# A change to a kernel

A Trainium2 kernel in Tile for eight cores. Each change is traced through the code before it is run; then its result is given, and at the end why.

## The inputs

From the reference program:

~~~python
D_MODEL = 1024
BATCH = 1
SEQ = 512
DEPTH = 1
N_MIXERS = 2
EPS = 1e-6
POOL_WINDOWS = (2, 4, 8, 16)
POOL_GROUPS = 4
POOL_GC = D_MODEL // POOL_GROUPS
MLSTM_HEADS = 8
MLSTM_DV = D_MODEL // MLSTM_HEADS
MLSTM_DQK = MLSTM_DV // 2
QK_W = MLSTM_HEADS * MLSTM_DQK
V_W = MLSTM_HEADS * MLSTM_DV
IN_W = 2 * QK_W + 2 * V_W + 2 * MLSTM_HEADS
CONV_K = 4
CHUNK = 64
N_GROUPS = 4
EXPERTS_PER_GROUP = 4
N_EXPERTS = N_GROUPS * EXPERTS_PER_GROUP
TOP_K = 2
D_FF_EXPERT = D_MODEL // 2
N_POOL = (DEPTH + N_MIXERS - 1) // N_MIXERS
N_MLSTM = DEPTH // N_MIXERS
kernel_name = "hybrid_pool_mlstm_hmoe"
_drawn_inputs = setup_float32
def setup_float32(seed: int = 0) -> dict:
    key = jax.random.key(0)
    ks = jax.random.split(key, 20)
    D = D_MODEL
    f32 = jnp.float32
    nrm = lambda k, shape, s: jax.random.normal(k, shape, f32) * s
    b_f = (jnp.tile(jnp.linspace(3.0, 6.0, MLSTM_HEADS, dtype=f32)[None], (N_MLSTM, 1))
           + nrm(ks[8], (N_MLSTM, MLSTM_HEADS), 0.1))
    return {
        "x": nrm(ks[0], (BATCH, SEQ, D), 1.0),
        "mix_norm": 1.0 + nrm(ks[1], (DEPTH, D), 0.02),
        "pool_w": nrm(ks[2], (N_POOL, POOL_GROUPS, POOL_GC, POOL_GC), POOL_GC ** -0.5),
        "pool_scale": 1.0 + nrm(ks[3], (N_POOL, D), 0.02),
        "w_in": nrm(ks[4], (N_MLSTM, D, IN_W), D ** -0.5),
        "conv_w": nrm(ks[5], (N_MLSTM, CONV_K, 2 * QK_W), CONV_K ** -0.5),
        "conv_b": nrm(ks[6], (N_MLSTM, 2 * QK_W), 0.01),
        "gate_bias_i": nrm(ks[7], (N_MLSTM, MLSTM_HEADS), 0.01),
        "gate_bias_f": b_f,
        "head_norm": 1.0 + nrm(ks[9], (N_MLSTM, V_W), 0.02),
        "w_out": nrm(ks[10], (N_MLSTM, V_W, D), V_W ** -0.5),
        "ffn_norm": 1.0 + nrm(ks[11], (DEPTH, D), 0.02),
        "w_group_router": nrm(ks[12], (DEPTH, D, N_GROUPS), D ** -0.5),
        "b_group_router": nrm(ks[13], (DEPTH, N_GROUPS), 0.01),
        "w_expert_router": nrm(ks[14], (DEPTH, D, N_EXPERTS), D ** -0.5),
        "b_expert_router": nrm(ks[15], (DEPTH, N_EXPERTS), 0.01),
        "w_gate": nrm(ks[16], (DEPTH, N_EXPERTS, D, D_FF_EXPERT), D ** -0.5),
        "w_up": nrm(ks[17], (DEPTH, N_EXPERTS, D, D_FF_EXPERT), D ** -0.5),
        "w_down": nrm(ks[18], (DEPTH, N_EXPERTS, D_FF_EXPERT, D), D_FF_EXPERT ** -0.5),
        "final_norm": 1.0 + nrm(ks[19], (D,), 0.02),
    }
def setup_float32(seed=0):
    import zlib
    import numpy as np
    out = dict(_drawn_inputs(seed))
    spreads = {}
    factors = {'b_group_router': 7.232,
     'b_expert_router': 19.464,
     'final_norm': 8.014,
     'pool_scale': 3.102,
     'ffn_norm': 3.166}
    for name, (base, spread) in spreads.items():
        noise = np.random.default_rng([zlib.crc32(name.encode()), seed]).standard_normal(out[name].shape)
        drawn = base * np.exp(spread * noise) if base else spread * noise
        out[name] = __import__('jax').numpy.asarray(drawn.astype(out[name].dtype))
    for name, factor in factors.items():
        out[name] = (out[name] * factor).astype(out[name].dtype)
    return out
def setup_inputs():
    return {k: jnp.asarray(v).astype(jnp.bfloat16) for k, v in setup_float32(0).items()}
~~~

## The kernel

This version passes the check below.

~~~python
import numpy as np
from concourse import bass, mybir
from concourse.libnrt import PhysicalAddress, logical_to_physical_core_id
from concourse.kernels.custom_comms.operand import get_peer_info
ALL = ("core_a", "core_b", "hbm")
BF = mybir.dt.bfloat16
F32 = mybir.dt.float32
ALU = mybir.AluOpType
ACTF = mybir.ActivationFunctionType
AX = mybir.AxisListType
POOL = mybir.EngineType.Pool
G8 = [list(range(8))]
D = 1024
T = 512
WINDOWS = (2, 4, 8, 16)
E = 96
EPS = 1e-6
def input_shard_spec():
    return {
        "w_gate": (None, ALL, None, None),
        "w_up": (None, ALL, None, None),
        "w_down": (None, ALL, None, None),
    }
def _phys(arm, r):
    lg = arm.logical - arm.logical % 8 + r
    p = logical_to_physical_core_id(lg, arm.node_id_4, trn_type="TRN2")
    return PhysicalAddress.from_phys(p % 128, node_id=arm.node_id_4)
def _peer(arm, r):
    return get_peer_info(arm.pa, _phys(arm, r))
def _incs(arm, senders):
    return sum(
        bin(get_peer_info(_phys(arm, r), arm.pa).peer_dma_mask).count("1") for r in senders
    )
def _pool_matrix():
    b = np.zeros((2, 80, 4, 64), np.float32)
    for first in range(2):
        base = 0 if first == 0 else 64
        for gi, w in enumerate(WINDOWS):
            for t in range(64):
                cnt = min(base + t + 1, w)
                for dt in range(w):
                    src = t - dt
                    if src >= 0:
                        b[first, src, gi, t] += 1.0 / cnt
                    elif first == 1:
                        b[first, 80 + src, gi, t] += 1.0 / cnt
                b[first, t, gi, t] -= 1.0
    sel = np.zeros((2, 80, 64), np.float32)
    sel[0, 0:64] = np.eye(64)
    sel[1, 16:80] = np.eye(64)
    b = b.reshape(2, 80, 256)
    b[1] = np.concatenate([b[1, 64:80], b[1, 0:64]], 0)
    return np.concatenate([b, sel], 2).reshape(2 * 80, 320)
def _consts_bf():
    c = np.zeros((128, 608), np.float32)
    c[:, 0:128] = np.triu(np.ones((128, 128)), 1)
    c[:, 128:256] = 1.0
    c[:, 256:352] = np.arange(1, 97)[None, :]
    c[:, 352:608] = (np.arange(2)[:, None, None] * 16 + np.zeros((1, 8, 1)) + np.arange(1, 17)[None, None, :]).reshape(1, 256)
    return c
def kernel(tc, ins, outs):
    import ml_dtypes
    nc = tc.nc
    out = outs[0][0]
    V, A, P, PE = nc.vector, nc.scalar, nc.gpsimd, nc.tensor
    x = ins["x"][0]
    cbf_d = nc.inline_tensor(_consts_bf().astype(ml_dtypes.bfloat16), name="cbf_d")
    id_d = nc.inline_tensor(np.eye(128).astype(ml_dtypes.bfloat16), name="id_d")
    b_d = nc.inline_tensor(_pool_matrix(), name="b_d")
    pid = nc.sync.partition_id()
    vpid = nc.vector.partition_id()
    with tc.sbuf_pool(name="sb", bufs=1) as sb, tc.psum_pool(name="ps", bufs=1) as ps, tc.manual_schedule():
        def bank(i, shape, dt, name):
            return ps.tile(shape, dt, name=name, tag=f"b{i}")
        mhalf = sb.tile([128, 1], F32, name="mhalf")
        wz = sb.tile([128, 512], BF, name="wz")
        xts = sb.tile([128, 8, 128], BF, name="xts")
        dummy = sb.tile([1, 1], F32, name="dummy")
        V.memset(wz[:], 1.0)
        V.memset(mhalf[:], -0.5)
        V.memset(xts[:, :, 80:128], 0.0)
        dmb = [None]
        def warm(n, b=7):
            if not n:
                return
            if dmb[0] is None or dmb[0][0] != b:
                dmb[0] = (b, bank(b, [128, 512], F32, f"dmb{b}"))
            for _ in range(n):
                PE.matmul(dmb[0][1][:], lhsT=wz[:, 0:128], rhs=wz[:], start=True, stop=True)
        ident_t = sb.tile([128, 128], BF, name="ident")
        A.dma_start(ident_t[:], id_d[:, :])
        ident = ident_t[:]
        pw = [sb.tile([128, 4, 256], BF, name=f"pw{h}") for h in range(2)]
        def ld_pw(q, h):
            q.dma_start(pw[h][:], ins["pool_w"][0][2 * h:2 * h + 2].rearrange("g (k p) d -> p (g k) d", p=128))
        ld_pw(A, 0)
        A.activation(dummy[:], mhalf[0:1, :], ACTF.Exp)
        vecs = sb.tile([24, 128], BF, name="vecs")
        wre = sb.tile([8, 128, 16], BF, name="wre")
        wrg = sb.tile([8, 128, 4], BF, name="wrg")
        rb = sb.tile([64, 20], BF, name="rb")
        P.dma_start(vecs[0:8, :], ins["ffn_norm"][0].rearrange("(k p) -> k p", p=128))
        P.dma_start(vecs[8:16, :], ins["pool_scale"][0].rearrange("(k p) -> k p", p=128))
        P.dma_start(vecs[16:24, :], ins["mix_norm"][0].rearrange("(k p) -> k p", p=128))
        P.dma_start(wre[:], ins["w_expert_router"][0].rearrange("(k p) e -> k p e", p=128))
        P.dma_start(wrg[:], ins["w_group_router"][0].rearrange("(k p) e -> k p e", p=128))
        notfirst = (pid + 7) // 8
        xt = sb.tile([80, D], BF, name="xt")
        nc.sync.dma_start(xt[:], x[bass.ds((pid * 64 + 433 - notfirst * 16) % 433, 80), :])
        b_sb = sb.tile([80, 320], F32, name="b_sb")
        nc.sync.dma_start(b_sb[:], b_d[bass.ds(notfirst * 80, 80), :])
        ld_pw(nc.sync, 1)
        scb = sb.tile([128, D], BF, name="scb")
        nc.sync.dma_start(scb[:], ins["pool_scale"][0:1, :].to_broadcast([128, D]))
        cbf = sb.tile([128, 608], BF, name="cbf")
        nc.sync.dma_start(cbf[:], cbf_d[:, :])
        ffnb = sb.tile([64, D], BF, name="ffnb")
        nc.sync.dma_start(ffnb[:], ins["ffn_norm"][0:1, :].to_broadcast([64, D]))
        ustrict = cbf[:, 0:128]
        ones = cbf[:, 128:256]
        iotae = cbf[:, 256:352]
        iotas = cbf[:, 352:608]
        wg_d, wu_d, wd_d = ins["w_gate"][0], ins["w_up"][0], ins["w_down"][0]
        wg = [[sb.tile([128, 4, 512], BF, name=f"wg{e}{h}") for h in range(2)] for e in range(2)]
        wu = [[sb.tile([128, 4, 512], BF, name=f"wu{e}{h}") for h in range(2)] for e in range(2)]
        wd = [[sb.tile([128, 4, 512], BF, name=f"wd{e}{h}") for h in range(2)] for e in range(2)]
        def ldw(t, src):
            nc.sync.dma_start(t[:], src.rearrange("(k p) f -> p k f", p=128))
        def ldh(t, src, h):
            ldw(t[h], src[h * 512:(h + 1) * 512, :])
        ldh(wg[0], wg_d[0], 0)
        ldh(wg[0], wg_d[0], 1)
        ldh(wu[0], wu_d[0], 0)
        ldh(wu[0], wu_d[0], 1)
        ldh(wg[1], wg_d[1], 0)
        PIECES = ((0, 512), (512, 256), (768, 256))
        xin = [sb.tile([128, 2, 512], BF, name=f"xin{h}") for h in range(2)]
        win = sb.tile([128, 2, 16], BF, name="win")
        yret = [sb.tile([128, 2, n], BF, name=f"yret{o}") for o, n in PIECES]
        fin = [sb.tile([64, 8, 256], BF, name=f"fin{h}") for h in range(4)]
        def rsq(dst, a, b, n, c=EPS):
            P.tensor_scalar(dst, a, b, c, op0=ALU.add, op1=ALU.add)
            P.tensor_tensor(dst, dst, mhalf[0:n, :], op=ALU.pow)
        warm(6)
        junk = sb.tile([128, 512], BF, name="junk")
        junk2 = sb.tile([128, 512], BF, name="junk2")
        ssx = sb.tile([80, 2], F32, name="ssx")
        rx = sb.tile([80, 1], F32, name="rx")
        bp = sb.tile([80, 320], BF, name="bp")
        bpf = sb.tile([80, 256], F32, name="bpf")
        A.activation(junk[0:80, :], xt[:, 0:512], ACTF.Square, scale=1 / 32, accum_out=ssx[:, 0:1])
        V.scalar_tensor_tensor(junk2[0:80, :], xt[:, 512:1024], 1 / 1024, xt[:, 512:1024],
                               op0=ALU.mult, op1=ALU.mult, accum_out=ssx[:, 1:2])
        rsq(rx[:], ssx[:, 0:1], ssx[:, 1:2], 80)
        pwt = [sb.tile([128, 4, 256], BF, name=f"pwt{h}") for h in range(2)]
        pwp = [bank(1 + hh, [128, 4, 256], BF, f"pwp{hh}") for hh in range(2)]
        def tr_pw(hh):
            for gd in range(4):
                g2, dd = gd // 2, gd % 2
                for kk in range(2):
                    PE.transpose(pwp[hh][:, gd, kk * 128:(kk + 1) * 128],
                                 pw[hh][:, g2 * 2 + kk, dd * 128:(dd + 1) * 128], ident)
        tr_pw(0)
        vep = bank(3, [128, 3, 8], BF, "vep")
        PE.transpose(vep[:].rearrange("p a b -> p (a b)"), vecs[:], ident[0:24, 0:24])
        xtp = bank(0, [128, 8, 80], BF, "xtp")
        for k in range(8):
            PE.transpose(xtp[:, k, :], xt[:, k * 128:(k + 1) * 128], ident[0:80, 0:80])
        wrp = bank(6, [128, 20, 8], BF, "wrp")
        for e in range(16):
            PE.transpose(wrp[:, 4 + e, :], wre[:, :, e], ident[0:8, 0:8])
        for e in range(4):
            PE.transpose(wrp[:, e, :], wrg[:, :, e], ident[0:8, 0:8])
        tr_pw(1)
        warm(0)
        A.copy(pwt[0][:], pwp[0][:])
        vc = sb.tile([128, 3, 8], F32, name="vc")
        V.tensor_copy(bp[:, 256:320], b_sb[:, 256:320])
        V.tensor_copy(vc[:], vep[:])
        V.tensor_tensor(vc[:, 1, :], vc[:, 1, :], vc[:, 0, :], op=ALU.mult)
        mixc = vc[:, 2, :]
        w1v = sb.tile([128, 2, 8, 20], F32, name="w1v")
        whl = sb.tile([128, 2, 8, 40], BF, name="whl")
        for a in (1, 0):
            V.tensor_tensor(w1v[:, a], wrp[:].rearrange("p e k -> p k e"),
                            vc[:, a, :].unsqueeze(2).to_broadcast([128, 8, 20]), op=ALU.mult)
        V.tensor_scalar(bp[:, 0:256], b_sb[:, 0:256], rx[:], None, op0=ALU.mult)
        V.tensor_copy(whl[:, :, :, 0:20], w1v[:])
        V.tensor_tensor(whl[:, :, :, 20:40], w1v[:], whl[:, :, :, 0:20], op=ALU.subtract)
        A.copy(xts[:, :, 0:80], xtp[:])
        A.copy(pwt[1][:], pwp[1][:])
        A.activation(bpf[:], b_sb[:, 0:256], ACTF.Copy, scale=rx[:])
        pws = [sb.tile([128, 2, 2, 256], BF, name=f"pws{h}") for h in range(2)]
        scb4 = scb[:].rearrange("p (g d) -> p g d", g=4).unsqueeze(2).to_broadcast([128, 4, 2, 256])
        def mk_pws(eng, h):
            eng.tensor_tensor(pws[h][:], pw[h][:].rearrange("p (g k) d -> p g k d", k=2),
                              scb4[:, 2 * h:2 * h + 2], op=ALU.mult)
        mk_pws(P, 1)
        P.dma_start(rb[:, 0:4], ins["b_group_router"][0:1, :].to_broadcast([64, 4]))
        P.dma_start(rb[:, 4:20], ins["b_expert_router"][0:1, :].to_broadcast([64, 16]))
        ptp = bank(3, [128, 8, 64], F32, "ptp")
        for k in range(8):
            PE.matmul(ptp[:, k, :], lhsT=xt[:, k * 128:(k + 1) * 128],
                      rhs=bp[:, (k // 2) * 64:(k // 2 + 1) * 64], start=True, stop=True)
        pts = sb.tile([128, 8, 64], BF, name="pts")
        V.tensor_tensor(pts[:], ptp[:], mixc.unsqueeze(2).to_broadcast([128, 8, 64]), op=ALU.mult)
        mk_pws(V, 0)
        hps = [bank(4 + h, [64, 512], F32, f"hps{h}") for h in range(2)]
        for h in range(2):
            PE.matmul(hps[h][:], lhsT=bp[:, 256:320], rhs=xt[:, h * 512:(h + 1) * 512], start=True, stop=False)
        mps = bank(6, [128, 8, 20], F32, "mps")
        for g in range(4):
            for kk in range(2):
                n = 0
                for dd in range(2):
                    for w in range(2):
                        PE.matmul(mps[:, g * 2 + kk, :],
                                  lhsT=pwt[g // 2][:, (g % 2) * 2 + dd, kk * 128:(kk + 1) * 128],
                                  rhs=whl[:, 1, g * 2 + dd, 20 * w:20 * w + 20], start=(n == 0), stop=(n == 3))
                        n += 1
        w2 = sb.tile([128, 8, 20], F32, name="w2")
        w2hl = sb.tile([128, 8, 40], BF, name="w2hl")
        V.tensor_tensor(w2[:], mps[:], mixc.unsqueeze(2).to_broadcast([128, 8, 20]), op=ALU.mult)
        V.tensor_copy(w2hl[:, :, 0:20], w2[:])
        V.tensor_tensor(w2hl[:, :, 20:40], w2[:], w2hl[:, :, 0:20], op=ALU.subtract)
        ups = bank(0, [128, 5, 40], F32, "ups")
        for k in range(8):
            PE.matmul(ups[:, 4, :], lhsT=xts[:, k, :], rhs=whl[:, 0, k, :], start=(k == 0), stop=(k == 7))
        ssh = sb.tile([64, 2], F32, name="ssh")
        for h in range(2):
            for g2 in range(2):
                for kk in range(2):
                    PE.matmul(hps[h][:, g2 * 256:(g2 + 1) * 256], lhsT=pts[:, (h * 2 + g2) * 2 + kk, :],
                              rhs=pws[h][:, g2, kk, :], start=False, stop=(g2 == 1 and kk == 1))
            A.activation(junk[0:64, :], hps[h][:], ACTF.Square, scale=1 / 32, accum_out=ssh[:, h:h + 1])
        rh = sb.tile([64, 1], F32, name="rh")
        rsq(rh[:], ssh[:, 0:1], ssh[:, 1:2], 64)
        for k in range(8):
            PE.matmul(ups[:, k // 2, :], lhsT=xts[:, k, :], rhs=w2hl[:, k, :], start=(k % 2 == 0), stop=(k % 2 == 1))
        us = sb.tile([80, 5, 20], F32, name="us")
        V.tensor_copy(us[:], ups[0:80, :, 20:40])
        V.tensor_tensor(us[:], ups[0:80, :, 0:20], us[:], op=ALU.add)
        lps = bank(2, [64, 20], F32, "lps")
        for g in range(5):
            PE.matmul(lps[:], lhsT=(bpf[:, g * 64:(g + 1) * 64] if g < 4 else b_sb[:, 256:320]),
                      rhs=us[:, g, :], start=(g == 0), stop=(g == 4))
        xn = sb.tile([64, D], BF, name="xn")
        lg = sb.tile([64, 20], F32, name="lg")
        def mk_xn(h):
            V.tensor_tensor(xn[:, h * 512:(h + 1) * 512], hps[h][:], ffnb[:, h * 512:(h + 1) * 512], op=ALU.mult)
        mk_xn(0)
        warm(0)
        V.scalar_tensor_tensor(lg[:], lps[:], rh[:], rb[:], op0=ALU.mult, op1=ALU.add)
        ngm = sb.tile([64, 1], F32, name="ngm")
        V.tensor_reduce(ngm[:], lg[:, 0:4], axis=AX.X, op=ALU.max, negate=True)
        gex = sb.tile([64, 4], F32, name="gex")
        gsum = sb.tile([64, 1], F32, name="gsum")
        A.activation(gex[:], lg[:, 0:4], ACTF.Exp, bias=ngm[:], accum_out=gsum[:])
        gneg = sb.tile([64, 4], F32, name="gneg")
        V.tensor_scalar(gneg[:], lg[:, 0:4], ngm[:], 0.0, op0=ALU.add, op1=ALU.is_lt)
        elm = sb.tile([64, 4, 4], F32, name="elm")
        V.scalar_tensor_tensor(elm[:], gneg[:].unsqueeze(2).to_broadcast([64, 4, 4]), -1e30,
                               lg[:, 4:20].rearrange("p (a b) -> p a b", a=4), op0=ALU.mult, op1=ALU.add)
        elf = elm[:].rearrange("p a b -> p (a b)")
        m8 = sb.tile([64, 8], F32, name="m8")
        pmx = sb.tile([64, 8], F32, name="pmx")
        V.tensor_reduce(pmx[:], elm[:].rearrange("p a (c b) -> p (a c) b", b=2), axis=AX.X, op=ALU.max)
        V.max(m8[:], elf)
        mask8 = sb.tile([64, 8], BF, name="mask8")
        V.tensor_scalar(mask8[:], pmx[:], m8[:, 1:2], None, op0=ALU.is_ge)
        nm1 = sb.tile([64, 1], F32, name="nm1")
        V.tensor_scalar(nm1[:], m8[:, 0:1], -1.0, None, op0=ALU.mult)
        mk_xn(1)
        pps = bank(0, [64, 8], F32, "pps")
        PE.matmul(pps[:], lhsT=ustrict[0:64, 0:64], rhs=mask8[:], start=True, stop=True)
        eex = sb.tile([64, 16], F32, name="eex")
        A.activation(eex[:], elf, ACTF.Exp, bias=nm1[:])
        pos8 = sb.tile([64, 8], BF, name="pos8")
        V.scalar_tensor_tensor(pos8[:], pps[:], 1.0, mask8[:], op0=ALU.add, op1=ALU.mult)
        pd = sb.tile([64, 2, 8, 16], BF, name="pd")
        V.tensor_tensor(pd[:], iotas[0:64, :].rearrange("p (j s q) -> p j s q", j=2, s=8),
                        pos8[:].unsqueeze(1).unsqueeze(3).to_broadcast([64, 2, 8, 16]), op=ALU.is_equal)
        pdr = sb.tile([64, 2, 128], BF, name="pdr")
        V.tensor_scalar(pdr[:].rearrange("p j s -> p (j s)"), pd[:].rearrange("p j s q -> p (j s q)"),
                        rh[:], None, op0=ALU.mult)
        e2 = sb.tile([64, 16], F32, name="e2")
        esum = sb.tile([64, 1], F32, name="esum")
        V.scalar_tensor_tensor(e2[:], elf, m8[:, 1:2], eex[:], op0=ALU.is_ge, op1=ALU.mult, accum_out=esum[:])
        rden = sb.tile([64, 1], F32, name="rden")
        V.tensor_tensor(rden[:], esum[:], gsum[:], op=ALU.mult)
        V.reciprocal(rden[:], rden[:])
        comb = sb.tile([64, 16], BF, name="comb")
        V.tensor_scalar(comb[:], e2[:], rden[:], None, op0=ALU.mult)
        def pdj(j):
            return pd[:, j].rearrange("p s q -> p (s q)")
        def a2a(cc, dst, src, sem):
            return cc.remote_dma_broadcast_einops(
                dst, src, remote_sem=sem, rearrange="R (S p) j c -> S (R p) j c", sizes={"p": 16})
        hf = sb.tile([64, D], F32, name="hf")
        wsnd = sb.tile([128, 2, 16], BF, name="wsnd")
        xsnd = [sb.tile([128, 2, 512], BF, name=f"xsnd{h}") for h in range(2)]
        pret = sb.tile([128, 2, 64], BF, name="pret")
        fnb = sb.tile([64, D], BF, name="fnb")
        idf = sb.tile([64, 64], F32, name="idf")
        with tc.collective(replica_groups=G8, shared_outs=[win[:], xin[0][:], xin[1][:]], sems=3, stream="disp") as cc:
            sps = [[bank((1, 2, 3, 6)[h * 2 + j], [128, 512], F32, f"sps{h}{j}") for j in range(2)] for h in range(2)]
            def disp(h):
                for j in range(2):
                    PE.matmul(sps[h][j][:], lhsT=pdr[:, j, :], rhs=xn[:, h * 512:(h + 1) * 512], start=True, stop=True)
            disp(0)
            wps = bank(0, [128, 2, 16], F32, "wps")
            for j in range(2):
                PE.matmul(wps[:, j, :], lhsT=pdj(j), rhs=comb[:], start=True, stop=True)
            disp(1)
            A.copy(xsnd[0][:, 0, :], sps[0][0][:])
            V.tensor_copy(wsnd[:], wps[:])
            V.tensor_copy(xsnd[0][:, 1, :], sps[0][1][:])
            i0 = a2a(cc, win[:], wsnd[:], cc.sems[0])
            i1 = a2a(cc, xin[0][:], xsnd[0][:], cc.sems[1])
            A.copy(xsnd[1][:, 0, :], sps[1][0][:])
            V.tensor_copy(xsnd[1][:, 1, :], sps[1][1][:])
            i2 = a2a(cc, xin[1][:], xsnd[1][:], cc.sems[2])
            V.tensor_copy(wg[1][1][0:1, 0, 0:1], xsnd[1][0:1, 1, 0:1])
            ldh(wg[1], wg_d[1], 1)
            ldh(wu[1], wu_d[1], 0)
            ldh(wu[1], wu_d[1], 1)
            for e, h in ((0, 0), (0, 1), (1, 0), (1, 1)):
                ldw(wd[e][h], wd_d[e][:, h * 512:(h + 1) * 512])
            nc.sync.dma_start(fnb[:], ins["final_norm"][:].unsqueeze(0).to_broadcast([64, D]))
            prp = bank(0, [128, 2, 64], BF, "prp")
            for j in range(2):
                PE.transpose(prp[:, j, :], pdj(j), ident[0:64, 0:64])
            A.copy(pret[:], prp[:])
            for h in range(2):
                A.copy(hf[:, h * 512:(h + 1) * 512], hps[h][:])
            V.tensor_copy(idf[:], ident[0:64, 0:64])
            warm(6)
            cc.wait_inc(cc.sems[0], i0, acquire=[win[:]])
            cc.wait_inc(cc.sems[1], i1, acquire=[xin[0][:]])
            cc.wait_inc(cc.sems[2], i2, acquire=[xin[1][:]])
        for h in range(4):
            P.memset(fin[h][:], 0.0)
        wm = win[:, :, bass.ds(vpid * 2, 2)]
        mk = sb.tile([128, 2, 2], BF, name="mk")
        V.tensor_scalar(mk[:], wm, 0.0, None, op0=ALU.is_gt)
        qps = bank(1, [128, 2, 2], F32, "qps")
        PE.matmul(qps[:, 0, :], lhsT=ustrict, rhs=mk[:, 0, :], start=True, stop=True)
        PE.matmul(qps[:, 1, :], lhsT=ustrict, rhs=mk[:, 1, :], start=True, stop=False)
        PE.matmul(qps[:, 1, :], lhsT=ones, rhs=mk[:, 0, :], start=False, stop=True)
        pos = sb.tile([128, 2, 2], BF, name="pos")
        V.scalar_tensor_tensor(pos[:], qps[:], 1.0, mk[:], op0=ALU.add, op1=ALU.mult)
        pg = sb.tile([128, 2, 2, E], BF, name="pg")
        V.tensor_tensor(pg[:], iotae.unsqueeze(1).unsqueeze(1).to_broadcast([128, 2, 2, E]),
                        pos[:].unsqueeze(3).to_broadcast([128, 2, 2, E]), op=ALU.is_equal)
        wmc = sb.tile([128, 2, 2], BF, name="wmc")
        V.tensor_copy(wmc[:], wm)
        xe = [sb.tile([128, 2, 2, E], BF, name=f"xe{kp}") for kp in range(4)]
        for kp in range(4):
            xps = bank(2 + kp, [128, 2, 2 * E], F32, f"xps{kp}")
            for k2 in range(2):
                k = kp * 2 + k2
                for j in range(2):
                    PE.matmul(xps[:, k2, :], lhsT=xin[k // 4][:, j, (k % 4) * 128:(k % 4 + 1) * 128],
                              rhs=pg[:, j].rearrange("p e s -> p (e s)"), start=(j == 0), stop=(j == 1))
            (A.copy if kp % 2 == 0 else V.tensor_copy)(
                xe[kp][:].rearrange("p k e s -> p k (e s)"), xps[:])
        wcp = bank(1, [E, 2], F32, "wcp")
        cps = bank(0, [E, 2, 2, 128], BF, "cps")
        for e in range(2):
            for j in range(2):
                PE.transpose(cps[:, e, j, :], pg[:, j, e, :], ident)
        for e in range(2):
            for j in range(2):
                PE.matmul(wcp[:, e:e + 1], lhsT=pg[:, j, e, :], rhs=wmc[:, j, e:e + 1], start=(j == 0), stop=(j == 1))
        wcol = sb.tile([E, 2], F32, name="wcol")
        V.tensor_scalar(wcol[:], wcp[:], 0.5, None, op0=ALU.mult)
        cmb = sb.tile([E, 2, 2, 128], BF, name="cmb")
        A.copy(cmb[:], cps[:])
        act = [[sb.tile([128, 2, E], BF, name=f"act{e}{fp}") for fp in range(2)] for e in range(2)]
        th = sb.tile([128, 2, 4, E], F32, name="th")
        t1 = sb.tile([128, 2, 4, E], F32, name="t1")
        for e in range(2):
            for fp in range(2):
                bb = ((6, 7), (2, 3))[fp] if e == 0 else ((0, 1), (6, 7))[fp]
                hg = bank(bb[0], [128, 2, E], F32, f"hg{e}{fp}")
                hu = bank(bb[1], [128, 2, E], F32, f"hu{e}{fp}")
                for dst, w in ((hg, wg[e]), (hu, wu[e])):
                    for f2 in range(2):
                        ft = fp * 2 + f2
                        for k in range(8):
                            PE.matmul(dst[:, f2, :], lhsT=w[k // 4][:, k % 4, ft * 128:(ft + 1) * 128],
                                      rhs=xe[k // 2][:, k % 2, e, :], start=(k == 0), stop=(k == 7))
                fs = slice(fp * 2, fp * 2 + 2)
                A.activation(th[:, e, fs], hg[:], ACTF.Tanh, scale=0.5)
                V.scalar_tensor_tensor(t1[:, e, fs], th[:, e, fs], 1.0, hg[:], op0=ALU.add, op1=ALU.mult)
                V.tensor_tensor(act[e][fp][:], t1[:, e, fs], hu[:], op=ALU.mult)
        ye = [[sb.tile([E, n], BF, name=f"ye{e}{o}") for o, n in PIECES] for e in range(2)]
        ysnd = [sb.tile([128, 2, n], BF, name=f"ysnd{o}") for o, n in PIECES]
        vpp = [None] * 3
        with tc.collective(replica_groups=G8, shared_outs=[t[:] for t in yret], sems=3, stream="ret") as cc:
            ysp = [None] * 3
            def down(e, o, n, b):
                yep = bank(b, [E, n], F32, f"yep{e}{o}")
                for q in range(4):
                    PE.matmul(yep[:], lhsT=act[e][q // 2][:, q % 2, :], rhs=wd[e][o // 512][:, q, o % 512:o % 512 + n],
                              start=(q == 0), stop=(q == 3))
                return yep
            def ev(eng, dst, src, e):
                if eng is A:
                    A.activation(dst, src, ACTF.Copy, scale=wcol[:, e:e + 1])
                else:
                    V.tensor_scalar(dst, src, wcol[:, e:e + 1], None, op0=ALU.mult)
            def comb_rows(e, i, js=(0, 1)):
                for j in js:
                    PE.matmul(ysp[i][j][:], lhsT=cmb[:, e, j, :], rhs=ye[e][i][:], start=(e == 0), stop=(e == 1))
            def send(i):
                V.tensor_copy(ysnd[i][:, 0, :], ysp[i][0][:])
                A.copy(ysnd[i][:, 1, :], ysp[i][1][:])
                return a2a(cc, yret[i][:], ysnd[i][:], cc.sems[i])
            def mk(i, j, b):
                return bank(b, [128, PIECES[i][1]], F32, f"ysp{i}{j}")
            ya = down(0, 0, 512, 4)
            ev(A, ye[0][0][:], ya[:], 0)
            yb = down(0, 512, 512, 5)
            ev(V, ye[0][1][:], yb[:, 0:256], 0)
            ev(V, ye[0][2][:], yb[:, 256:512], 0)
            ysp[0] = [mk(0, 0, 0), mk(0, 1, 1)]
            ysp[1] = [mk(1, 0, 2), mk(1, 1, 3)]
            ya = down(1, 0, 512, 6)
            ev(A, ye[1][0][:], ya[:], 1)
            comb_rows(0, 0)
            comb_rows(0, 1)
            yb = down(1, 512, 256, 4)
            ev(V, ye[1][1][:], yb[:], 1)
            ysp[2] = [mk(2, 0, 7), None]
            comb_rows(0, 2, (0,))
            yc = down(1, 768, 256, 5)
            comb_rows(1, 0)
            ev(A, ye[1][2][:], yc[:], 1)
            i0 = send(0)
            ysp[2][1] = mk(2, 1, 6)
            comb_rows(0, 2, (1,))
            comb_rows(1, 1)
            comb_rows(1, 2)
            i1 = send(1)
            i2 = send(2)
            for i, (o, n) in enumerate(PIECES):
                vpp[i] = bank((0, 1, 5)[i], [64, n], F32, f"vp{i}")
                PE.matmul(vpp[i][:], lhsT=idf[:], rhs=hf[:, o:o + n], start=True, stop=False)
            warm(0, b=4)
            cc.wait_inc(cc.sems[0], i0, acquire=[yret[0][:]])
            cc.wait_inc(cc.sems[1], i1, acquire=[yret[1][:]])
            cc.wait_inc(cc.sems[2], i2, acquire=[yret[2][:]])
        ssv = sb.tile([64, 4], F32, name="ssv")
        rv = sb.tile([64, 1], F32, name="rv")
        rva = sb.tile([64, 1], F32, name="rva")
        vf = [sb.tile([64, n], F32, name=f"vf{o}") for o, n in PIECES]
        for i, (o, n) in enumerate(PIECES):
            for j in range(2):
                PE.matmul(vpp[i][:], lhsT=pret[:, j, :], rhs=yret[i][:, j, :], start=False, stop=(j == 1))
        A.activation(junk[0:64, 0:512], vpp[0][:], ACTF.Square, scale=1 / 32, accum_out=ssv[:, 0:1])
        A.activation(junk[0:64, 0:256], vpp[1][:], ACTF.Square, scale=1 / 32, accum_out=ssv[:, 1:2])
        V.tensor_tensor(vf[0][:], vpp[0][:], fnb[:, 0:512], op=ALU.mult)
        P.tensor_scalar(rva[:], ssv[:, 0:1], ssv[:, 1:2], EPS, op0=ALU.add, op1=ALU.add)
        A.activation(junk[0:64, 0:256], vpp[2][:], ACTF.Square, scale=1 / 32, accum_out=ssv[:, 2:3])
        V.tensor_tensor(vf[1][:], vpp[1][:], fnb[:, 512:768], op=ALU.mult)
        rsq(rv[:], ssv[:, 2:3], rva[:], 64, 0.0)
        V.tensor_tensor(vf[2][:], vpp[2][:], fnb[:, 768:1024], op=ALU.mult)
        with tc.collective(replica_groups=G8, shared_outs=[f[:] for f in fin], sems=4, stream="fin") as cc:
            V.tensor_scalar(fin[0][:, 0, :], vf[0][:, 0:256], rv[:], None, op0=ALU.mult)
            A.activation(fin[1][:, 0, :], vf[0][:, 256:512], ACTF.Copy, scale=rv[:])
            V.tensor_scalar(fin[2][:, 0, :], vf[1][:], rv[:], None, op0=ALU.mult)
            A.activation(fin[3][:, 0, :], vf[2][:], ACTF.Copy, scale=rv[:])
            for arm in tc.SwitchCoreId([POOL], n=128):
                r = arm.logical % 8
                if r:
                    pr = _peer(arm, 0)
                    for h in range(4):
                        cc.remote_dma(fin[h][:, r, :], fin[h][:, 0, :], remote_sem=cc.sems[h], pid=pr.peer_pid,
                                      routing_id=pr.peer_routing_id, dma_engine_mask=pr.peer_dma_mask)
                else:
                    cc.wait_entry_barrier(synchronizes=[f[:] for f in fin])
                    for h in range(4):
                        cc.wait_inc(cc.sems[h], _incs(arm, range(1, 8)), acquire=[fin[h][:]])
        for h in range(4):
            nc.sync.dma_start(out[:, h * 256:(h + 1) * 256].rearrange("(r p) c -> p r c", r=8), fin[h][:])
~~~

## The check

Each version is built for the chip and then run in the instruction-level simulator with its race detector on. The run must end, and the outputs must be finite and agree with the reference within bounds. A version can fail by a data race, a semaphore race, a deadlock, NaN or inf, wrong values, a read of memory that it has not written, or a refusal by the build. The simulator fills memory that was never written with NaN and refuses most reads of bytes that still belong to an earlier tile. Tile gives a tile its slot at its first write; tiles of one tag take their slots in the order in which the code first writes them, while other ready work may be reordered; a deadlock over slots is found when the kernel is built. The race detector takes semaphore waits and drains, with what follows from them, as order. Queue order serves between TensorE's matmuls and transposes, except in the row-tile case below; on another engine it does not order a compute instruction's write after an earlier compute instruction's read, whatever the distance. It also counts as data races, when nothing orders them, two engines on one PSUM bank and 32-partition quadrant, reads included; two matmuls from different row tiles of one tiling mode into one bank and quadrant; and two Pool instructions in which different Q7 cores both read or both write the same 16 partitions, the cores being counted from each operand's start partition. A wait on an engine's compute instruction covers its earlier compute instructions. Most reads of SBUF or PSUM bytes last written under another tensor's name are refused, padding included.

## Change 1, to the kernel above

~~~diff
--- before.py
+++ after.py
@@ -96,22 +96,24 @@
         ld_pw(A, 0)
         A.activation(dummy[:], mhalf[0:1, :], ACTF.Exp)
         vecs = sb.tile([24, 128], BF, name="vecs")
-        wre = sb.tile([8, 128, 16], BF, name="wre")
         wrg = sb.tile([8, 128, 4], BF, name="wrg")
         rb = sb.tile([64, 20], BF, name="rb")
+        wr = sb.tile([128, 8, 20], BF, name="wr")
+        P.dma_start(wrg[:], ins["w_group_router"][0].rearrange("(k p) e -> k p e", p=128))
         P.dma_start(vecs[0:8, :], ins["ffn_norm"][0].rearrange("(k p) -> k p", p=128))
         P.dma_start(vecs[8:16, :], ins["pool_scale"][0].rearrange("(k p) -> k p", p=128))
         P.dma_start(vecs[16:24, :], ins["mix_norm"][0].rearrange("(k p) -> k p", p=128))
-        P.dma_start(wre[:], ins["w_expert_router"][0].rearrange("(k p) e -> k p e", p=128))
-        P.dma_start(wrg[:], ins["w_group_router"][0].rearrange("(k p) e -> k p e", p=128))
+        P.dma_start(rb[:, 0:4], ins["b_group_router"][0:1, :].to_broadcast([64, 4]))
+        P.dma_start(rb[:, 4:20], ins["b_expert_router"][0:1, :].to_broadcast([64, 16]))
         notfirst = (pid + 7) // 8
         xt = sb.tile([80, D], BF, name="xt")
         nc.sync.dma_start(xt[:], x[bass.ds((pid * 64 + 433 - notfirst * 16) % 433, 80), :])
         b_sb = sb.tile([80, 320], F32, name="b_sb")
         nc.sync.dma_start(b_sb[:], b_d[bass.ds(notfirst * 80, 80), :])
-        ld_pw(nc.sync, 1)
         scb = sb.tile([128, D], BF, name="scb")
         nc.sync.dma_start(scb[:], ins["pool_scale"][0:1, :].to_broadcast([128, D]))
+        A.dma_start(wr[:, :, 4:20], ins["w_expert_router"][0].rearrange("(k p) e -> p k e", p=128))
+        ld_pw(nc.sync, 1)
         cbf = sb.tile([128, 608], BF, name="cbf")
         nc.sync.dma_start(cbf[:], cbf_d[:, :])
         ffnb = sb.tile([64, D], BF, name="ffnb")
@@ -139,7 +141,7 @@
         yret = [sb.tile([128, 2, n], BF, name=f"yret{o}") for o, n in PIECES]
         fin = [sb.tile([64, 8, 256], BF, name=f"fin{h}") for h in range(4)]
         def rsq(dst, a, b, n, c=EPS):
-            P.tensor_scalar(dst, a, b, c, op0=ALU.add, op1=ALU.add)
+            V.tensor_scalar(dst, a, b, c, op0=ALU.add, op1=ALU.add)
             P.tensor_tensor(dst, dst, mhalf[0:n, :], op=ALU.pow)
         warm(6)
         junk = sb.tile([128, 512], BF, name="junk")
@@ -162,32 +164,28 @@
                                  pw[hh][:, g2 * 2 + kk, dd * 128:(dd + 1) * 128], ident)
         tr_pw(0)
         vep = bank(3, [128, 3, 8], BF, "vep")
+        wrp = bank(6, [128, 4, 8], BF, "wrp")
         PE.transpose(vep[:].rearrange("p a b -> p (a b)"), vecs[:], ident[0:24, 0:24])
+        for e in range(4):
+            PE.transpose(wrp[:, e, :], wrg[:, :, e], ident[0:8, 0:8])
         xtp = bank(0, [128, 8, 80], BF, "xtp")
         for k in range(8):
             PE.transpose(xtp[:, k, :], xt[:, k * 128:(k + 1) * 128], ident[0:80, 0:80])
-        wrp = bank(6, [128, 20, 8], BF, "wrp")
-        for e in range(16):
-            PE.transpose(wrp[:, 4 + e, :], wre[:, :, e], ident[0:8, 0:8])
-        for e in range(4):
-            PE.transpose(wrp[:, e, :], wrg[:, :, e], ident[0:8, 0:8])
-        tr_pw(1)
-        warm(0)
         A.copy(pwt[0][:], pwp[0][:])
         vc = sb.tile([128, 3, 8], F32, name="vc")
-        V.tensor_copy(bp[:, 256:320], b_sb[:, 256:320])
         V.tensor_copy(vc[:], vep[:])
         V.tensor_tensor(vc[:, 1, :], vc[:, 1, :], vc[:, 0, :], op=ALU.mult)
         mixc = vc[:, 2, :]
+        V.tensor_copy(bp[:, 256:320], b_sb[:, 256:320])
+        V.tensor_copy(wr[:, :, 0:4], wrp[:].rearrange("p e k -> p k e"))
         w1v = sb.tile([128, 2, 8, 20], F32, name="w1v")
         whl = sb.tile([128, 2, 8, 40], BF, name="whl")
         for a in (1, 0):
-            V.tensor_tensor(w1v[:, a], wrp[:].rearrange("p e k -> p k e"),
-                            vc[:, a, :].unsqueeze(2).to_broadcast([128, 8, 20]), op=ALU.mult)
+            V.tensor_tensor(w1v[:, a], wr[:], vc[:, a, :].unsqueeze(2).to_broadcast([128, 8, 20]), op=ALU.mult)
         V.tensor_scalar(bp[:, 0:256], b_sb[:, 0:256], rx[:], None, op0=ALU.mult)
+        A.copy(xts[:, :, 0:80], xtp[:])
         V.tensor_copy(whl[:, :, :, 0:20], w1v[:])
         V.tensor_tensor(whl[:, :, :, 20:40], w1v[:], whl[:, :, :, 0:20], op=ALU.subtract)
-        A.copy(xts[:, :, 0:80], xtp[:])
         A.copy(pwt[1][:], pwp[1][:])
         A.activation(bpf[:], b_sb[:, 0:256], ACTF.Copy, scale=rx[:])
         pws = [sb.tile([128, 2, 2, 256], BF, name=f"pws{h}") for h in range(2)]
@@ -195,19 +193,19 @@
         def mk_pws(eng, h):
             eng.tensor_tensor(pws[h][:], pw[h][:].rearrange("p (g k) d -> p g k d", k=2),
                               scb4[:, 2 * h:2 * h + 2], op=ALU.mult)
-        mk_pws(P, 1)
-        P.dma_start(rb[:, 0:4], ins["b_group_router"][0:1, :].to_broadcast([64, 4]))
-        P.dma_start(rb[:, 4:20], ins["b_expert_router"][0:1, :].to_broadcast([64, 16]))
+        mk_pws(P, 0)
+        hps = [bank(4 + h, [64, 512], F32, f"hps{h}") for h in range(2)]
+        for h in range(2):
+            PE.matmul(hps[h][:], lhsT=bp[:, 256:320], rhs=xt[:, h * 512:(h + 1) * 512], start=True, stop=False)
+        warm(1)
         ptp = bank(3, [128, 8, 64], F32, "ptp")
         for k in range(8):
             PE.matmul(ptp[:, k, :], lhsT=xt[:, k * 128:(k + 1) * 128],
                       rhs=bp[:, (k // 2) * 64:(k // 2 + 1) * 64], start=True, stop=True)
+        tr_pw(1)
         pts = sb.tile([128, 8, 64], BF, name="pts")
         V.tensor_tensor(pts[:], ptp[:], mixc.unsqueeze(2).to_broadcast([128, 8, 64]), op=ALU.mult)
-        mk_pws(V, 0)
-        hps = [bank(4 + h, [64, 512], F32, f"hps{h}") for h in range(2)]
-        for h in range(2):
-            PE.matmul(hps[h][:], lhsT=bp[:, 256:320], rhs=xt[:, h * 512:(h + 1) * 512], start=True, stop=False)
+        mk_pws(V, 1)
         mps = bank(6, [128, 8, 20], F32, "mps")
         for g in range(4):
             for kk in range(2):
@@ -227,7 +225,7 @@
         for k in range(8):
             PE.matmul(ups[:, 4, :], lhsT=xts[:, k, :], rhs=whl[:, 0, k, :], start=(k == 0), stop=(k == 7))
         ssh = sb.tile([64, 2], F32, name="ssh")
-        for h in range(2):
+        for h in (1, 0):
             for g2 in range(2):
                 for kk in range(2):
                     PE.matmul(hps[h][:, g2 * 256:(g2 + 1) * 256], lhsT=pts[:, (h * 2 + g2) * 2 + kk, :],
@@ -237,6 +235,10 @@
         rsq(rh[:], ssh[:, 0:1], ssh[:, 1:2], 64)
         for k in range(8):
             PE.matmul(ups[:, k // 2, :], lhsT=xts[:, k, :], rhs=w2hl[:, k, :], start=(k % 2 == 0), stop=(k % 2 == 1))
+        xn = sb.tile([64, D], BF, name="xn")
+        def mk_xn(h):
+            V.tensor_tensor(xn[:, h * 512:(h + 1) * 512], hps[h][:], ffnb[:, h * 512:(h + 1) * 512], op=ALU.mult)
+        mk_xn(1)
         us = sb.tile([80, 5, 20], F32, name="us")
         V.tensor_copy(us[:], ups[0:80, :, 20:40])
         V.tensor_tensor(us[:], ups[0:80, :, 0:20], us[:], op=ALU.add)
@@ -244,12 +246,9 @@
         for g in range(5):
             PE.matmul(lps[:], lhsT=(bpf[:, g * 64:(g + 1) * 64] if g < 4 else b_sb[:, 256:320]),
                       rhs=us[:, g, :], start=(g == 0), stop=(g == 4))
-        xn = sb.tile([64, D], BF, name="xn")
         lg = sb.tile([64, 20], F32, name="lg")
-        def mk_xn(h):
-            V.tensor_tensor(xn[:, h * 512:(h + 1) * 512], hps[h][:], ffnb[:, h * 512:(h + 1) * 512], op=ALU.mult)
         mk_xn(0)
-        warm(0)
+        warm(4)
         V.scalar_tensor_tensor(lg[:], lps[:], rh[:], rb[:], op0=ALU.mult, op1=ALU.add)
         ngm = sb.tile([64, 1], F32, name="ngm")
         V.tensor_reduce(ngm[:], lg[:, 0:4], axis=AX.X, op=ALU.max, negate=True)
@@ -270,7 +269,6 @@
         V.tensor_scalar(mask8[:], pmx[:], m8[:, 1:2], None, op0=ALU.is_ge)
         nm1 = sb.tile([64, 1], F32, name="nm1")
         V.tensor_scalar(nm1[:], m8[:, 0:1], -1.0, None, op0=ALU.mult)
-        mk_xn(1)
         pps = bank(0, [64, 8], F32, "pps")
         PE.matmul(pps[:], lhsT=ustrict[0:64, 0:64], rhs=mask8[:], start=True, stop=True)
         eex = sb.tile([64, 16], F32, name="eex")
@@ -296,12 +294,11 @@
         def a2a(cc, dst, src, sem):
             return cc.remote_dma_broadcast_einops(
                 dst, src, remote_sem=sem, rearrange="R (S p) j c -> S (R p) j c", sizes={"p": 16})
-        hf = sb.tile([64, D], F32, name="hf")
+        hf = sb.tile([64, D], BF, name="hf")
         wsnd = sb.tile([128, 2, 16], BF, name="wsnd")
         xsnd = [sb.tile([128, 2, 512], BF, name=f"xsnd{h}") for h in range(2)]
         pret = sb.tile([128, 2, 64], BF, name="pret")
         fnb = sb.tile([64, D], BF, name="fnb")
-        idf = sb.tile([64, 64], F32, name="idf")
         with tc.collective(replica_groups=G8, shared_outs=[win[:], xin[0][:], xin[1][:]], sems=3, stream="disp") as cc:
             sps = [[bank((1, 2, 3, 6)[h * 2 + j], [128, 512], F32, f"sps{h}{j}") for j in range(2)] for h in range(2)]
             def disp(h):
@@ -333,8 +330,7 @@
             A.copy(pret[:], prp[:])
             for h in range(2):
                 A.copy(hf[:, h * 512:(h + 1) * 512], hps[h][:])
-            V.tensor_copy(idf[:], ident[0:64, 0:64])
-            warm(6)
+            warm(2)
             cc.wait_inc(cc.sems[0], i0, acquire=[win[:]])
             cc.wait_inc(cc.sems[1], i1, acquire=[xin[0][:]])
             cc.wait_inc(cc.sems[2], i2, acquire=[xin[1][:]])
@@ -434,19 +430,19 @@
             ev(V, ye[1][1][:], yb[:], 1)
             ysp[2] = [mk(2, 0, 7), None]
             comb_rows(0, 2, (0,))
+            comb_rows(1, 0)
             yc = down(1, 768, 256, 5)
-            comb_rows(1, 0)
-            ev(A, ye[1][2][:], yc[:], 1)
             i0 = send(0)
             ysp[2][1] = mk(2, 1, 6)
+            comb_rows(1, 1)
+            ev(A, ye[1][2][:], yc[:], 1)
             comb_rows(0, 2, (1,))
-            comb_rows(1, 1)
             comb_rows(1, 2)
             i1 = send(1)
             i2 = send(2)
             for i, (o, n) in enumerate(PIECES):
                 vpp[i] = bank((0, 1, 5)[i], [64, n], F32, f"vp{i}")
-                PE.matmul(vpp[i][:], lhsT=idf[:], rhs=hf[:, o:o + n], start=True, stop=False)
+                PE.matmul(vpp[i][:], lhsT=ident[0:64, 0:64], rhs=hf[:, o:o + n], start=True, stop=False)
             warm(0, b=4)
             cc.wait_inc(cc.sems[0], i0, acquire=[yret[0][:]])
             cc.wait_inc(cc.sems[1], i1, acquire=[yret[1][:]])
@@ -470,7 +466,7 @@
             V.tensor_scalar(fin[0][:, 0, :], vf[0][:, 0:256], rv[:], None, op0=ALU.mult)
             A.activation(fin[1][:, 0, :], vf[0][:, 256:512], ACTF.Copy, scale=rv[:])
             V.tensor_scalar(fin[2][:, 0, :], vf[1][:], rv[:], None, op0=ALU.mult)
-            A.activation(fin[3][:, 0, :], vf[2][:], ACTF.Copy, scale=rv[:])
+            P.tensor_scalar(fin[3][:, 0, :], vf[2][:], rv[:], None, op0=ALU.mult)
             for arm in tc.SwitchCoreId([POOL], n=128):
                 r = arm.logical % 8
                 if r:
~~~

### Trace

1. The diff, hunk by hunk.
 - Router loads: `wre` is dropped. `wr` [128, 8, 20] BF is added; columns 4:20 come by an A-queue DMA. The `rb` loads move up, and `ld_pw(nc.sync, 1)` moves later.
 - `rsq`: its first op moves from Pool to Vector.
 - Transposes: `wrp` shrinks to [128, 4, 8] on b6, `tr_pw(1)` is removed from its place, `wr[:, :, 0:4]` is filled from `wrp`, and `w1v` reads `wr`. The `xts` copy moves earlier.
 - `mk_pws` swaps halves between P and V. The opening `hps` matmuls move up, `warm(1)` is added on b7, and `tr_pw(1)` reappears after the `ptp` matmuls.
 - The `ssh` loop runs h = 1, 0; `mk_xn(1)` moves up; `warm(4)` is added.
 - `hf` becomes BF, `idf` goes, and the last warm in "disp" becomes `warm(2)`.
 - Expert tail: `comb_rows`, `ev` and `send` are reordered.
 - `fin[3][:, 0, :]` is written by Pool.

2. Who writes all of `wr` before `w1v` reads it? `A.dma_start(wr[:, :, 4:20], ...)` writes 16 of the 20 columns for all 128 partitions and 8 k. `V.tensor_copy(wr[:, :, 0:4], wrp[:].rearrange("p e k -> p k e"))` writes the other 4. For e = 0 to 3, `PE.transpose(wrp[:, e, :], wrg[:, :, e], ident[0:8, 0:8])` turns an [8, 128] input into [128, 8], so `wrp` is full. Both writers of `wr` precede the `w1v` loop, and the columns are disjoint. The DMA's runs are short, which costs time only. Closed.

3. Does Vector in `rsq` have legal operands? `ssx`, `ssh`, `ssv` and `rva` are fp32 SBUF columns on one start partition. The first op's Vector output is read by Pool's pow, a cross-engine dependency that Tile tracks. Legal.

4. `tr_pw(1)` is the only writer of `pwp[1]`, which is `bank(2, [128, 4, 256], BF, "pwp1")`. The old order was `tr_pw(0)`, other transposes, `tr_pw(1)`, `A.copy(pwt[0][:], pwp[0][:])`, then later `A.copy(pwt[1][:], pwp[1][:])`. Was the second copy moved along with its transposes? In the hunk that ends with `mk_pws`, the line `A.copy(pwt[1][:], pwp[1][:])` is unmarked context, standing after the `whl` subtraction and before `A.activation(bpf[:], ...)`. It stays there.

5. The order in the new text, run by hand: `tr_pw(0)` writes `pwp[0]` on b1 (gd = 0 to 3, kk = 0, 1: 8 transposes). `vep`, `wrp` and `xtp` follow, then `A.copy(pwt[0][:], pwp[0][:])`, which is sound. Next come the Vector work, `A.copy(xts[:, :, 0:80], xtp[:])` and `A.copy(pwt[1][:], pwp[1][:])`. After that come `bpf`, `mk_pws(P, 0)`, the opening `hps` matmuls, `warm(1)` and eight `ptp` matmuls. Only then does `tr_pw(1)` write `pwp[1]`.

6. Could anything else have written `pwp[1]` by the time of that copy? The first loop trip is `pwp[0]` on b1, the second is `pwp[1]` on b2. Tag b2 has first `pwp1`, then `lps`, then `sps01` in code order; no tile on b2 comes before `pwp1`. Within `tr_pw`, the index is `pwp[hh]`, and hh = 0 touches only b1. So no write to `pwp[1]`, and none to bank 2, stands before the read.

7. Could dependency tracking place the copy after the transposes? Dependencies follow the order of the code as it is traced: a read depends on earlier writes, and a later write waits for the earlier read. With no earlier write, the copy has no producer; `tr_pw(1)` becomes a later write that must follow the copy. The block also runs under `tc.manual_schedule()`. The copy therefore reads a tile with no bytes of its own: all 2 KiB per partition are unwritten. `pwt[1]` then goes into `mps` for g = 2, 3 through `lhsT=pwt[g // 2]`, so the contents matter too. The Trainium skill's PSUM page says that data persists in PSUM between executes, so the silicon would give stale content; the simulator treats it as never written. This is a certain fault.

8. The remaining moves. `hps` matmuls read `bp[:, 256:320]`, filled by V before; b4 and b5 have no earlier tile. `warm(1)` writes b7, already opened by `warm(6)`, with `wz` full. `mk_pws(V, 1)` reads `pw[1]` and `scb`, both loaded by sync. `mk_xn(1)` reads `hps[1]` after its accumulation closes and after `ffnb`; h = 1 before 0 only changes the order over separate banks.

9. `hf` BF is written from `hps` and multiplied with `ident[0:64, 0:64]`, also BF, into fp32 `vpp`; dtypes match. The rounding is at bf16 level on the residual, and the output goes out as bf16 anyway. Small.

10. The tail: `comb_rows(1, 0)` needs `ye[1][0]`, evicted from b6 earlier. `yc` on b5 follows the two V evictions of the old `yb`. `ysp[2][1]` takes b6 after `ya` is evicted. For j = 1 of piece 2, `comb_rows(0, 2, (1,))` starts the group before `comb_rows(1, 2)` ends it, and `ev(A, ye[1][2][:], ...)` comes before the latter. `vp2` takes b5 after that eviction. Sound.

11. Pool writing `fin[3][:, 0, :]` reads `vf[2]` and `rv`, all SBUF; the earlier Pool memset of `fin[3]` covers the same 64 partitions from 0, so the same cores work on the same rows, and sends come later on the Pool arms. Legal.

12. Weighing: the one fault is the ACT copy out of `pwp[1]` ahead of its only writer, met early, before any exchange, and on every schedule. NaN or wrong values would only be its consequences, and the access itself is refused first. A build error over a tile with no slot is a lesser possibility. The forecast is a read of memory never written.

Verdict before the run: it reads memory that it has not written, or goes out of bounds (chance of passing: 3 in 100).

### Result

The version read memory that it had not written, or went out of bounds.

~~~text
concourse.bass_interp.WorkerFailure: Worker process crashed during simulation: 1 (exit code 1), 2 (exit code 1), 3 (exit code 1), 4 (exit code 1), 5 (exit code 1), 6 (exit code 1), 7 (exit code 1), 8 (exit code 1)
Worker 1 raised RuntimeError: Attempt to read data for psum tensor pwp1_188 (id: 3) accessed memory that's uninitialized
(The other workers' errors are in this exception's `raised`, and on stderr.)
~~~

## Trying a fix

Steps 5 to 7 found it. The message's psum tensor pwp1_188 is `pwp[1]`, read by `A.copy(pwt[1][:], pwp[1][:])` before the moved `tr_pw(1)` writes it. The copy must follow those transposes and precede the `mps` matmuls, so it goes directly behind `tr_pw(1)`.

~~~diff
--- before.py
+++ after.py
@@ -187,5 +187,4 @@
         V.tensor_copy(whl[:, :, :, 0:20], w1v[:])
         V.tensor_tensor(whl[:, :, :, 20:40], w1v[:], whl[:, :, :, 0:20], op=ALU.subtract)
-        A.copy(pwt[1][:], pwp[1][:])
         A.activation(bpf[:], b_sb[:, 0:256], ACTF.Copy, scale=rx[:])
         pws = [sb.tile([128, 2, 2, 256], BF, name=f"pws{h}") for h in range(2)]
@@ -204,4 +203,5 @@
                       rhs=bp[:, (k // 2) * 64:(k // 2 + 1) * 64], start=True, stop=True)
         tr_pw(1)
+        A.copy(pwt[1][:], pwp[1][:])
         pts = sb.tile([128, 8, 64], BF, name="pts")
         V.tensor_tensor(pts[:], ptp[:], mixc.unsqueeze(2).to_broadcast([128, 8, 64]), op=ALU.mult)
~~~

All eight transposes fill `pwp[1]` before the copy, and `pwt[1]` is full before `mps` reads it. On b2 `lps` still waits for the copy. No tile or byte is added, and Scalar waits only for earlier TensorE work, so no cycle arises. What the first fault may have hidden is a race in the reordered tail or the bf16 rounding of `hf`; both look sound by recount, which leaves a moderate risk. Chance of passing: 88 in 100.

The patched version passed the check.

The pass confirms the order and shows that the fault had hidden no second one in the simulator; the patched version was not run on a chip. The patch cures the fault: the copy waits for the transposes that feed it, and no other order is added. Every other edit of the change stays, the late `tr_pw(1)` included. The tail and the bf16 `hf` passed with the rest, but no run tested those hunks alone.

## Why change 1 failed

The rule is that Tile takes dependencies from accesses in traced order: a read waits for a write only if that write stands before it in the code, and a later write can only wait for the read. Before the change `tr_pw(1)` stood ahead of both PSUM evictions, and that order alone gave the second copy its data.

A chip would be harmed too, though not run: by the Trainium skill's PSUM page PSUM keeps whatever earlier kernels left, so `pwt[1]` would hold stale data (zeros for the first kernel in a fresh process), and `lhsT=pwt[g // 2]` carries it into the `mps` products for g = 2 and 3, and through the sum in `lps` into all the router logits.

The trace in hindsight. One detail of step 4 is false: the hunk that holds the copy ends with the `pws` list, and `mk_pws` stands in the next hunk; nothing rests on it. The deciding steps 5, 6 and 7 hold, and the failing run bears them out. That run says nothing of steps 8 to 11, but the patched version keeps those edits unchanged and passed, so in the simulator they hold together.

To carry over. When a change moves a helper call that fills a PSUM tile, find every read of that tile and check that the writer still comes first in the code, an unmarked context line in the diff included.
